# A change to a kernel

A Trainium2 kernel in raw Bass. Each change is traced through the code before it is run; then its result is given, and at the end why.

## The inputs

From the reference program:

~~~python
D_MODEL = 1024
BATCH = 1
SEQ = 256
DEPTH = 4
N_MIXERS = 3
N_CONV_LAYERS = (DEPTH + 2) // 3
N_LRU_LAYERS = (DEPTH + 1) // 3
N_MLA_LAYERS = DEPTH // 3
CONV_WIDTH = 3
LRU_WIDTH = 1280
LRU_BLOCKS = 10
LRU_BLOCK_W = LRU_WIDTH // LRU_BLOCKS
LRU_CONV_WIDTH = 4
LRU_C = 8.0
MLA_HEADS = 8
Q_LORA_RANK = 384
KV_LORA_RANK = 256
QK_NOPE_DIM = 128
QK_ROPE_DIM = 64
V_HEAD_DIM = 128
ROPE_THETA = 10000.0
Q_BLOCK = 128
D_FF = ((8 * D_MODEL // 3 + 255) // 256) * 256
NORM_EPS = 1e-6
DEPTH_2 = 2
GRID_W = 64
CTX_LEN = 256
N_MIXERS_2 = 2
N_ATT_LAYERS = (DEPTH_2 + 1) // 2
N_MLSTM_LAYERS = DEPTH_2 // 2
ATT_HEADS = 8
ATT_KV_HEADS = 2
ATT_GROUP = ATT_HEADS // ATT_KV_HEADS
ATT_HEAD_DIM = D_MODEL // ATT_HEADS
ROPE_PAIRS_PER_AXIS = ATT_HEAD_DIM // 4
MLSTM_HEADS = 4
MLSTM_V_DIM = D_MODEL // MLSTM_HEADS
MLSTM_QK_DIM = MLSTM_V_DIM // 2
MLSTM_CONV_W = 3
MLSTM_CHUNK = 64
D_FF_2 = 2816
N_MOD = 9
DEEPNORM_ALPHA = (2.0 * DEPTH_2) ** 0.25
LN_EPS = 1e-5
RMS_EPS = 1e-6
def setup_inputs(seed=0):
    out = dict(first_inputs(seed))
    for name, value in second_inputs(seed + 1).items():
        if name != "x":
            out[name + "_2"] = value
    return out
def setup_inputs(seed=0):
    import zlib
    import numpy as np
    out = dict(_drawn_inputs(seed))
    spreads = {}
    factors = {'lru_conv_b': 8.0,
     'lru_gate_a_b': 8.0,
     'lru_gate_x_b': 8.0,
     'mla_q_norm': 8.0,
     'mla_kv_norm': 8.0,
     'mla_qn_norm': 8.0,
     'mla_qr_norm': 8.0,
     'mla_kn_norm': 8.0,
     'mla_kr_norm': 8.0,
     'ctx_2': 5.026,
     'ada_b_2': 6.459,
     'att_q_gain_2': 25.854,
     'att_k_gain_2': 26.404,
     'ml_conv_w_2': 2.725,
     'ml_conv_b_2': 64.0,
     'ml_norm_g_2': 47.738}
    for name, (base, spread) in spreads.items():
        noise = np.random.default_rng([zlib.crc32(name.encode()), seed]).standard_normal(out[name].shape)
        drawn = base * np.exp(spread * noise) if base else spread * noise
        out[name] = __import__('jax').numpy.asarray(drawn.astype(out[name].dtype))
    for name, factor in factors.items():
        out[name] = (out[name] * factor).astype(out[name].dtype)
    return out
~~~

## The kernel

This version passes the check below. Parts that the changes do not touch are left out, as marked.

~~~python
from contextlib import ExitStack
import math
import numpy as np
import concourse.bass as bass
from concourse import mybir
P = 128
D = 1024
T = 256
T2 = 2 * T
KD = D // P
FF = 2816
KF = FF // P
# ... lines 13 to 15 left out
HEADS, ROPE, NOPE = 8, 64, 128
Q_RANK, KV_RANK = 384, 256
N_MOD = 9
# ... lines 19 to 23 left out
AHEAD = 3
FIRST_SPLITS = (2, 4, 6)
BANKS = 4
MOD_WIDTH = 512
MOD_GROUPS = DEPTH_2 * N_MOD * D // MOD_WIDTH
MOD_BODIES = MOD_GROUPS // DEPTH
MOD_SLOTS = 4
MOD_AFTER = {0: (0, 1), 1: (2,), 2: (3,), 3: ()}
# ... lines 32 to 58 left out
N_ML_CONST = 3 * P
class Product:
    def __init__(self, name, outs, ktiles, width, weights, row=0, cuts=None, per_chunk=1, cols=None,
                 readers=None, mods=None):
        self.name, self.outs, self.ktiles, self.width = name, outs, ktiles, width
        self.weights, self.row = weights, row
# ... lines 65 to 68 left out
        self.mods = mods
# ... lines 70 to 127 left out
class Tally:
    def __init__(self, engine, sem):
        self.engine, self.sem, self.n, self.i, self.per = engine, sem, 0, None, 0
    def at(self, n):
        return n if self.i is None else n + self.i * self.per
    def did(self, ins, by=1):
        ins.then_inc(self.sem, by)
        self.n += by
        return self.n
    def expect(self, by=1):
        self.n += by
        self.engine.wait_ge(self.sem, self.at(self.n))
        return self.n
    def need(self, n):
        if n > 0:
            self.engine.wait_ge(self.sem, self.at(n))
    def skip(self, n=1):
        self.n += n
    def link(self, ins):
        self.need(self.did(ins))
# ... lines 148 to 152 left out
def build_blocks(nc, dram, out):
    stages = plan()
    first_out, first_chunk, o, c = [], [], 0, 0
# ... lines 156 to 195 left out
    with ctx:
        def sem(name):
            return ctx.enter_context(nc.semaphore(name))
        place = [nc.sbuf_base + (-nc.sbuf_base) % 32]
        def sb(name, shape, dt=F32, at=None):
            where = place if at is None else at
            t = nc.alloc_sbuf_tensor_at(name, shape, dt, offset=where[0])
            size = 4
            for x in shape[1:]:
                size *= x
            where[0] += size + (-size) % 32
            assert where[0] <= nc.sbuf_usable_end, (name, where[0], nc.sbuf_usable_end)
            return t
# ... lines 209 to 217 left out
        mod_rows = silu[0:4, :, T:T2]
# ... lines 219 to 230 left out
        at = [region]
# ... lines 232 to 234 left out
        at = [region]
# ... lines 236 to 240 left out
        at = [region]
# ... lines 242 to 251 left out
        at = [region]
# ... lines 253 to 270 left out
        at = [region]
# ... lines 272 to 278 left out
        at = after_mla
# ... lines 280 to 284 left out
        at = [region]
        ml_const = sb("ml_const", [P, N_ML_CONST], F32, at)
        ml_pad = sb("ml_pad", [P, 2, T + 2], F32, at)
        ml_cv = sb("ml_cv", [P, 2, 2, T], F32, at)
        ml_q = sb("ml_q", [P, 4, T], F32, at)
        ml_k = sb("ml_k", [P, 4, T2], F32, at)
        ml_vt = sb("ml_vt", [P, 4, D], F32, at)
        ml_og = sb("ml_og", [P, KD, T], F32, at)
# ... lines 293 to 305 stand in the diff
        lo_split = sem("lo_split")
        part_used = sem("part_used")
        out_ready = sem("out_ready")
        read_dve = sem("read_dve")
        read_act = sem("read_act")
        operand_ready = sem("operand_ready")
# ... lines 312 to 316 left out
        mod_landed = [sem(f"mod_landed_{i}") for i in range(MOD_SLOTS)]
        mod_hi_split = sem("mod_hi_split")
        mod_lo_split = sem("mod_lo_split")
        mod_used = sem("mod_used")
        mod_rows_copied = sem("mod_rows_copied")
# ... lines 322 to 329 left out
        pe_ready = sem("pe_ready")
# ... lines 331 to 334 left out
        probs_ready = sem("probs_ready")
        probs_scaled = sem("probs_scaled")
        transposed = sem("transposed")
        turned = sem("turned")
# ... lines 339 to 344 stand in the diff
        stored = sem("stored")
        def const(name, n=None, rows=P):
            a = CONST_AT[name]
            return cst[0:rows, a:a + (n or CONST_SIZES[name])]
        def param(name, i=0, rows=P):
            a = PARAM_AT[name] + i
            return par[0:rows, a:a + 1]
        ones = const("ones")
# ... lines 353 to 356 left out
        def mla_norms():
            sel = [ma_const[0:32, P * n:P * n + P] for n in range(5)]
            one = [const("ident", rows=32)[:, r:r + 1].to_broadcast([32, P]) for r in range(16)]
            return ([(ma_q[:, h, :], h, False, param("qn_norm"), one[h]) for h in range(8)]
                    + [(ma_k[:, h, :], 8 + h, False, param("kn_norm"), one[8 + h]) for h in range(8)]
                    + [(ma_q[:, 8 + n, :], 16 + 2 * n, True, param("qr_norm"), sel[n]) for n in range(4)]
                    + [(ma_k[:, 8, :], 24, True, param("kr_norm"), sel[4])])
        def gqa_norms():
            one = [const("ident", rows=32)[:, r:r + 1].to_broadcast([32, P]) for r in range(16)]
            return ([(ga_q[:, h, :], h, False, param("att_q_gain"), one[h]) for h in range(8)]
# ... lines 367 to 369 left out
        def mla_units():
            units = []
            for h in range(HEADS):
                half = slice(64 * (h % 2), 64 * (h % 2) + 64)
                for i in range(2):
                    rows, keys = slice(i * P, i * P + P), (i + 1) * P
# ... lines 376 to 379 left out
        def gqa_units():
            units = []
            for h in range(HEADS):
                for i in range(4):
                    keys = slice(0, T2) if i < 2 else slice(T, T2)
                    units.append(([(ga_q[:, h, i * P:i * P + P], ga_k[:, h // 4, keys])],
# ... lines 386 to 396 left out
                groups.append(([(ga_vt[:, 2 + kt, v], kt, 0) for kt in range(2)],
                               x_hi[:, h, T:T2], x_lo[:, h, T:T2]))
            return groups
        def lat_keys(direction):
# ... lines 401 to 409 stand in the diff
            def small(dst, src):
                sp.dma_start(dst, src).then_inc(inputs_landed, 16)
            def load(k, j, i, iterations, per):
                s = stages[k]
                c = first_chunk[k] + j
# ... lines 415 to 419 left out
                if s.per_chunk > 1:
                    row, a = s.row + j, 0
                    step = per
                else:
                    row, a = s.row + tiles[0][0], tiles[0][1] * P
                    step = 4
                n = len(tiles) * P
                src = dram[s.weights][row if i is None else row + i * step, :, a:a + n]
                sp.dma_start(raw[:, c % SLOTS, 0:n], src).then_inc(landed[c % SLOTS], 16)
# ... lines 429 to 431 left out
            for k, s in enumerate(stages):
                start, count, per = bodies(k)
# ... lines 434 to 448 left out
        def _(pool):
# ... lines 450 to 453 left out
            pool.dma_start(ma_pos[:], dram["positions"].to_broadcast([P, T])).then_inc(consts_landed, 16)
# ... lines 455 to 457 left out
            pool.dma_start(ml_const[:], dram["ml_consts"]).then_inc(consts_landed, 16)
        @block.tensor
        def _(pe):
# ... lines 461 to 463 left out
            from_dve = Tally(pe, dve_ready)
# ... lines 465 to 511 left out
            def modulation(g, o, i):
                for j in MOD_AFTER[o]:
                    n = MOD_SLOTS * g + j + 1
                    pe.wait_ge(mod_lo_split, n if i is None else n + i * MOD_SLOTS)
# ... lines 516 to 521 left out
                    m.then_inc(mod_used, 1)
                if o == 3:
                    pe.wait_ge(mod_rows_copied, g + 1 if i is None else g + 1 + i)
# ... lines 525 to 587 left out
            def attention(units, groups):
                u0, g0 = cnt["u"], cnt["g"]
                def scores(u):
                    parts, keys, _ = units[u]
                    if u >= 2:
                        pe.wait_ge(probs_ready, u0 + u - 1)
                    for n, (q, kx) in enumerate(parts):
                        m = pe.matmul(ps[:, 4 + u % 2, 0:keys], q, kx, start=(n == 0), stop=(n == len(parts) - 1))
                    m.then_inc(scores_ready, 1)
                def turn(u):
                    keys = units[u][1]
# ... lines 599 to 605 left out
                def values(g):
                    pe.wait_ge(turned, u0 + 2 * g + 2)
                    if g >= 2:
                        pe.wait_ge(operand_ready, opnd.n + g - 1)
                    parts = groups[g][0]
                    for n, (v, kt, a) in enumerate(parts):
                        m = pe.matmul(ps[:, g % 2, a:T], v, so_pt[:, g % 2, kt, a:T], start=(n == 0),
                                      stop=(n == len(parts) - 1), skip_group_check=True)
                    m.then_inc(pv_done, 1)
                scores(0)
                for u in range(len(units)):
                    if u + 1 < len(units):
                        scores(u + 1)
                    if u % 2 == 0 and u >= 2:
                        values(u // 2 - 1)
                    turn(u)
                values(len(groups) - 1)
                cnt["u"] += len(units)
                cnt["g"] += len(groups)
            def mlstm():
                from_dve.expect()
                for t in range(4):
# ... lines 628 to 664 stand in the diff
            for k, s in enumerate(stages):
                if s.mods == 0:
                    from_dve.expect()
                opnd.n = operands_before[k] + FRESH[s.name]
                if s.name == "mla_uq":
# ... lines 670 to 696 left out
        def _(dve):
            step = Tally(dve, dve_step)
# ... lines 699 to 703 left out
            to_pe, from_pe = Tally(dve, dve_ready), Tally(dve, pe_ready)
            to_act, from_act = Tally(dve, for_act), Tally(dve, for_dve)
            head_sq, head_sq_used = Tally(dve, head_squares), Tally(dve, head_squares_used)
            region_done = Tally(dve, region_free)
            tallies = dict(step=step, opnd=opnd, silus=silus)
            link = step.link
            cnt = dict(u=0, g=0)
            split_to = [0]
            tt, ts, stt = dve.tensor_tensor, dve.tensor_scalar, dve.scalar_tensor_tensor
            def split(c, i=None, iterations=1, per=0):
                k, j = owner[c]
                n = len(stages[k].tiles_of(j)) * P
                slot = c % SLOTS
                dve.wait_ge(hi_split, linear(lambda x: x + 1, c, per, i, iterations))
                tt(w_lo[:, slot, 0:n], raw[:, slot, 0:n], w_hi[:, slot, 0:n].bitcast(F32),
                   ALU.subtract).then_inc(lo_split, 1)
            def split_ahead(k, o):
                last = min(first_chunk[k] + stages[k].chunk_of(o)[-1] + AHEAD, n_chunks - 1)
                while split_to[0] <= last:
# ... lines 723 to 732 stand in the diff
                       ALU.subtract).then_inc(mod_lo_split, 1)
            def arrived(k, o, i=None, iterations=1):
                g = first_out[k] + o
                dve.wait_ge(out_ready, linear(lambda x: x + 1, g, 4, i, iterations))
                s = stages[k]
# ... lines 738 to 742 left out
            def next_operand(o, gain, first=False):
                from_act.expect()
                opnd.did(stt(x_lo[:, o, 0:T], res[:, o, 0:T], gain, x_hi[:, o, 0:T].bitcast(F32),
                             ALU.mult, ALU.subtract))
                from_act.expect()
                if o == 0:
                    ins = dve.tensor_copy(acc[:, 0:T], silu[:, 0, 0:T])
                else:
                    ins = tt(acc[:, 0:T], acc[:, 0:T], silu[:, o % 2, 0:T], ALU.add)
# ... lines 752 to 774 left out
            def read_out(k, o, layer, i=None, iterations=1):
# ... lines 776 to 820 left out
                elif name == "mla_ukv":
                    dst = ma_k[:, o, :] if o < 8 else ma_v[:, o - 8, :]
# ... lines 823 to 849 left out
                elif name == "att_in":
                    dst = ga_q[:, o, :] if o < 8 else ga_k[:, o - 8, :] if o < 10 else ga_v[:, o - 10, :]
                    done_with(dve.tensor_copy(dst, bank))
                elif name == "ml_in":
                    if o == 0:
                        link(ts(ml_row[:, 0, :], bank[0:64, :], param("ml_bias_i", rows=64), None, ALU.add))
                        done_with(dve.tensor_copy(ml_row[:, 1, :], bank[64:P, :]))
                        link(ts(ml_row[:, 1, :], ml_row[:, 1, :], param("ml_bias_f", rows=64), None, ALU.add))
                    elif o < 9:
                        taps = [param("ml_conv_w", (o - 1) * 3 + j) for j in range(3)]
                        if o >= 3:
                            from_act.expect()
                        if o < 5:
                            done_with(dve.tensor_copy(ml_pad[:, 0, 1:T + 1], bank))
                            conv(ml_cv[:, o % 2, 0, :], lambda j: ml_pad[:, 0, j:j + T], taps, T,
                                 bias=param("ml_conv_b", o - 1), last=to_act.did)
                        else:
                            done_with(dve.tensor_copy(ml_pad[:, :, 1:T + 1], bank.rearrange("p (a t) -> p a t", a=2)))
                            conv(ml_cv[:, o % 2, :, :], lambda j: ml_pad[:, :, j:j + T], taps, T2,
# ... lines 869 to 874 stand in the diff
                s = stages[k]
                bank = arrived(k, o)
                w = s.width
                hs = halves(w)
                for a, b, v in hs:
                    gate = mod[:, layer, (2 + 3 * pos) * KD + o, v:v + 1]
                    ins = ts(prod[:, a:b], bank[:, a:b], gate, None, ALU.mult)
                    if b == w:
                        bank_read(k, o, ins)
                    else:
                        step.did(ins)
                link(stt(res[:, o, 0:w], res[:, o, 0:w], ALPHA, prod[:, 0:w], ALU.mult, ALU.add))
                if o == 0:
                    link(dve.tensor_copy(acc[:, 0:w], res[:, o, 0:w]))
                else:
                    ins = tt(acc[:, 0:w], acc[:, 0:w], res[:, o, 0:w], ALU.add)
# ... lines 891 to 893 left out
            def modulated(o, layer, pos, width):
                if o >= 2:
                    opnd.need(opnd.n - 1)
                for a, b, v in halves(width):
                    shift = mod[:, layer, 3 * pos * KD + o, v:v + 1]
                    scale = mod[:, layer, (3 * pos + 1) * KD + o, v:v + 1]
# ... lines 900 to 922 left out
            def log_sigmoid(x, t, n):
                link(stt(t[0], x, -1.0, x, ALU.mult, ALU.max))
                to_act.did(ts(t[0], t[0], -1.0, None, ALU.mult))
                from_act.expect()
                to_act.did(ts(t[2], t[1], 1.0, None, ALU.add))
                from_act.expect()
                link(stt(t[1], t[2], -1.0, t[1], ALU.add, ALU.subtract))
                link(dve.reciprocal(t[2], t[2]))
                link(tt(t[1], t[1], t[2], ALU.mult))
                link(tt(t[0], t[0], t[1], ALU.subtract))
                link(stt(x, x, 0.0, t[0], ALU.min, ALU.subtract))
# ... lines 934 to 969 left out
            def attention(units, groups, scale, masked):
                u0, g0 = cnt["u"], cnt["g"]
                def maximum(u):
                    keys, mask = units[u][1], units[u][2]
                    m = so_m[:, u % 2, :]
                    dve.wait_ge(scores_ready, u0 + u + 1)
                    src = ps[:, 4 + u % 2, 0:keys]
                    if u >= 2:
                        dve.wait_ge(probs_ready, u0 + u - 1)
                    if masked:
                        link(stt(so_s[:, u % 2, 0:keys], src, scale, mask, ALU.mult, ALU.add))
                        dve.tensor_reduce(m[:, 0:1], so_s[:, u % 2, 0:keys], AX.X, ALU.max,
                                          negate=True).then_inc(max_ready, 1)
                    else:
                        link(dve.tensor_reduce(m[:, 1:2], src, AX.X, ALU.max, negate=True))
                        ts(m[:, 0:1], m[:, 1:2], scale, None, ALU.mult).then_inc(max_ready, 1)
                def normalise(u):
                    keys = units[u][1]
                    dve.wait_ge(probs_ready, u0 + u + 1)
                    link(dve.reciprocal(so_m[:, u % 2, 3:4], so_m[:, u % 2, 2:3]))
                    p = so_p[:, u % 2, 0:keys]
                    ts(p, p, so_m[:, u % 2, 3:4], None, ALU.mult).then_inc(probs_scaled, 1)
# ... lines 992 to 997 left out
                        maximum(u + 1)
                    if u % 2 == 1 and u >= 3:
                        result(u // 2 - 1)
                    normalise(u)
# ... lines 1002 to 1014 stand in the diff
                        first = initial
                        for a in (T, 0):
                            d, s_, one = dst[rows, a:a + T], src[rows, a:a + T], r[3][rows, a:a + T]
                            if rev:
                                d, s_, one = d[:, ::-1], s_[:, ::-1], one[:, ::-1]
                            link(dve.tensor_tensor_scan(d, one, s_, first, ALU.mult, op))
                            end = a if rev else a + T - 1
                            first = dst[rows, end:end + 1]
                scan(r[4], r[1], 0.0, ALU.add)
                to_pe.did(tt(r[2], r[0], r[4], ALU.subtract))
# ... lines 1025 to 1072 stand in the diff
                        (to_act.did if v else step.did)(ins)
                    to_act.need(to_act.n)
                from_pe.skip(4)
                for h in range(4):
                    from_act.expect()
                    link(dve.reciprocal(ml_q[:, h, :], ml_q[:, h, :]))
                    for v in range(2):
                        n = 2 * h + v
                        x = ml_h[:, n, :]
                        link(tt(x, x, ml_q[:, h, :], ALU.mult))
                        link(stt(x, x, param("ml_norm_g", n), ml_og[:, n, :], ALU.mult, ALU.mult))
                        to_operand(x_hi[:, n, 0:T], x_lo[:, n, 0:T], x)
            def run(k, layer, pos):
                s = stages[k]
                count = sum(bodies(k, AHEAD)[:2]) if s.name in ("ffn_in", "ffn_in_2") else 0
                if s.mods is not None:
                    count = MOD_BODIES
                def one(o, i=None, iterations=1):
                    if s.readers[o] == "act":
                        return
                    if s.name in ("ffn_out_2", "att_out", "ml_out"):
                        delta(k, o, layer, pos)
                    else:
                        read_out(k, o, layer, i, iterations)
                o = 0
                if count:
                    split_ahead(k, 0)
                    assert split_to[0] == first_chunk[k] + AHEAD + 1
                    one(0)
                    split_ahead(k, 1)
                    one(1)
                    split_modulation(s, 1)
                    split_ahead(k, 2)
                    one(2)
                    split_modulation(s, 2)
                    split_ahead(k, 3)
                    one(3)
                    split_modulation(s, 3)
                    counts = dict(step=4, opnd=2, silus=2) if s.name == "ffn_in" else dict(step=2, opnd=2, silus=0)
                    with dve.Fori(0, count - 1) as i:
# ... lines 1113 to 1120 stand in the diff
                    split_to[0] += 4 * (count - 1)
                    o = 4 * count
                for o in range(o, s.outs):
                    split_ahead(k, o)
                    one(o)
                    split_modulation(s, o)
            def modulation(m):
                dve.wait_ge(mod_turned, (m + 1) * MOD_GROUPS // DEPTH_2)
                a = PARAM_AT["ada_b"] + 72 * m
                tt(mod[:, m], ps[:, 7, 0:144].rearrange("p (n v) -> p n v", v=2),
                   par[:, a:a + 72].unsqueeze(2).to_broadcast([P, 72, 2]), ALU.add).then_inc(mod_read, 1)
                dve.wait_ge(mod_read, m + 1)
                for q in range(3):
                    x = mod[:, m, (3 * q + 1) * KD:(3 * q + 2) * KD, :]
                    link(ts(x, x, 1.0, None, ALU.add))
                    if q != 1:
                        x = mod[:, m, (3 * q + 2) * KD:(3 * q + 3) * KD, :]
                        link(ts(x, x, 0.5, None, ALU.mult))
                for q in range(3):
# ... lines 1140 to 1142 left out
                    shift, scale = mod[:, m, 3 * q * KD:(3 * q + 1) * KD, :], mod[:, m, (3 * q + 1) * KD:(3 * q + 2) * KD, :]
# ... lines 1144 to 1236 left out
        def _(act):
            step = Tally(act, act_step)
# ... lines 1239 to 1241 left out
            to_pe, from_pe = Tally(act, act_ready), Tally(act, pe_ready)
            from_dve, to_dve = Tally(act, for_act), Tally(act, for_dve)
# ... lines 1244 to 1248 left out
            def split(c, i=None, iterations=1, per=0):
                k, j = owner[c]
                n = len(stages[k].tiles_of(j)) * P
                slot = c % SLOTS
                v = 16 * (c // SLOTS + 1)
                act.wait_ge(landed[slot], v if i is None else v + i * (16 * (per // SLOTS)))
                before = c - SLOTS
                if before >= 0:
                    v = linear(lambda x: done[x][1], before, per, i, iterations)
                    act.wait_ge(out_ready if done[before][0] == "out" else part_used, v)
                f(w_hi[:, slot, 0:n], raw[:, slot, 0:n], ACT.Copy).then_inc(hi_split, 1)
            def split_ahead(k, o):
                last = min(first_chunk[k] + stages[k].chunk_of(o)[-1] + AHEAD, n_chunks - 1)
                while split_to[0] <= last:
                    split(split_to[0])
                    split_to[0] += 1
            def mod_load(g, j, i=None):
                if g > 0:
                    n = MOD_SLOTS * (g - 1) + j + 1
                    act.wait_ge(mod_lo_split, n if i is None else n + i * MOD_SLOTS)
                src = MOD_SLOTS * g + j
                src = dram["w_ada"][src if i is None else src + i * MOD_SLOTS]
                act.dma_start(mod_w[:, 4 * j:4 * j + 4, T:T2],
                              src.rearrange("p (a b) -> p a b", b=T)).then_inc(mod_landed[j], 16)
            def mod_split(g, j, i=None):
                act.wait_ge(mod_landed[j], 16 * (g + 1) if i is None else 16 * (g + 1) + i * 16)
                if g > 0:
                    n = MOD_SLOTS * (g - 1) + j + 1
                    act.wait_ge(mod_used, n if i is None else n + i * MOD_SLOTS)
                rows = slice(4 * j, 4 * j + 4)
                f(mod_w_hi[:, rows, :], mod_w[:, rows, T:T2], ACT.Copy).then_inc(mod_hi_split, 1)
            def modulation(s, o, i=None):
# ... lines 1281 to 1303 stand in the diff
            def next_operand(o, gain):
                to_dve.did(f(x_hi[:, o, 0:T], res[:, o, 0:T], ACT.Identity, scale=gain))
                to_dve.did(f(silu[:, o % 2, 0:T], res[:, o, 0:T], ACT.Square))
            def modulated(o, layer, pos, w):
                for a, b, v in ((0, T, 0), (T, T2, 1))[:w // T]:
                    ins = f(x_hi[:, o, a:b], res[:, o, a:b], ACT.Identity,
                            bias=mod[:, layer, 3 * pos * KD + o, v:v + 1],
                            scale=mod[:, layer, (3 * pos + 1) * KD + o, v:v + 1])
                to_dve.did(ins)
            def read_out(k, o, i=None, iterations=1, layer=0):
# ... lines 1314 to 1316 left out
                if name == "ffn_in" and o % 2 == 0:
# ... lines 1318 to 1328 left out
                elif name == "lru_gate":
                    act.wait_ge(read_dve, freed[g][1])
                    to_dve.did(f(lr_g[:, o, :], lr_g[:, o, :], ACT.Gelu_apprx_tanh))
                elif name == "ml_in" and 1 <= o < 9:
                    from_dve.expect()
                    if o < 5:
# ... lines 1335 to 1340 stand in the diff
                    if name == "lru_gates":
                        n = o // 2
                        if o % 2 == 0:
                            ins = f(lr_r[:, n, :], bank, ACT.Sigmoid, bias=param("gate_a_b", n))
                        else:
                            ins = f(lr_i[:, n, :], bank, ACT.Sigmoid, bias=param("gate_x_b", n))
                    elif name == "ffn_in_2":
                        n = o // 2
                        if n >= 2 or i is not None:
# ... lines 1350 to 1354 left out
            def layer_norm(k, w, layer, pos):
                stat.skip()
                base = sq_used.n
                for o in range(KD):
                    from_dve.expect()
                    if o >= 2:
                        sq_used.need(base + o - 1)
# ... lines 1362 to 1366 left out
                def affine(o):
# ... lines 1368 to 1370 left out
                    return f(res[:, o, 0:w], res[:, o, 0:w], ACT.Identity, bias=param("ln_b", n),
                             scale=param("ln_g", n))
# ... lines 1373 to 1382 left out
            def log_sigmoid(t):
                from_dve.expect()
                to_dve.did(f(t[1], t[0], ACT.Exp))
                from_dve.expect()
                to_dve.did(f(t[0], t[2], ACT.Ln))
# ... lines 1388 to 1391 left out
            def head_norms(n, width):
                stat.expect()
                std.did(f(hn_rs[:, 0:width], ps[0:32, 4, 0:width], ACT.Sqrt, bias=const("eps", rows=32),
                          scale=const("row_scale", rows=32)))
                from_pe.skip(n)
            def attention(units, groups, scale, masked):
                u0, g0 = cnt["u"], cnt["g"]
                def weights(u):
                    keys = units[u][1]
                    m = so_m[:, u % 2, :]
                    act.wait_ge(max_ready, u0 + u + 1)
                    if u >= 2:
                        act.wait_ge(transposed, u0 + u - 1)
                    src = so_s[:, u % 2, 0:keys] if masked else ps[:, 4 + u % 2, 0:keys]
                    f(so_p[:, u % 2, 0:keys], src, ACT.Exp, bias=m[:, 0:1], scale=1.0 if masked else scale,
                      accum_out=m[:, 2:3]).then_inc(probs_ready, 1)
                def turn(u):
                    keys, g = units[u][1], u // 2
# ... lines 1410 to 1413 left out
                    f(so_pt[:, g % 2, 0:keys // P, a:a + P],
                      ps[:, 6 + u % 2, 0:keys].rearrange("p (k q) -> p k q", q=P), ACT.Copy).then_inc(turned, 1)
                weights(0)
                for u in range(len(units)):
                    if u + 1 < len(units):
                        weights(u + 1)
                    turn(u)
# ... lines 1421 to 1445 stand in the diff
                    for v in range(2):
                        ins = f(ml_sq(h, v), ml_h[:, 2 * h + v, :], ACT.Square)
# ... lines 1448 to 1454 stand in the diff
                if s.mods is not None:
                    count = MOD_BODIES - 1
                o = 0
                if count:
# ... lines 1459 to 1462 left out
                    with act.Fori(0, count - 1) as i:
                        silus.enter(i, 2 if s.name == "ffn_in" else 0)
                        for o in range(4, 8):
                            split(first_chunk[k] + o + AHEAD, i, count - 1, 4)
                            read_out(k, o, i, count - 1)
                            modulation(s, o, i)
                        silus.leave(count - 1)
                    split_to[0] += 4 * (count - 1)
                    o = 4 * count
# ... lines 1472 to 1575 left out
    inv = (10000.0 ** (-np.arange(0, ROPE, 2, dtype=np.float32) / ROPE)).astype(np.float32)
    put("inv_freq", inv[p % 32][:, None])
    scale = np.where(p < 16, 1.0 / NOPE, 1.0 / ROPE).astype(np.float32)
# ... lines 1579 to 1591 left out
    inv = (10000.0 ** (-np.arange(32, dtype=np.float32) / 32)).astype(np.float32)
# ... lines 1593 to 1628 left out
    for kind, at in ((0, 0), (2, 32), (1, 64), (3, 96)):
# ... lines 1630 to 1661 left out
    both = np.stack([a["c_2"].reshape(KD, P), a["c_ctx_2"].reshape(KD, P)], 0)
# ... lines 1663 to 1666 left out
def kernel(**inputs):
# ... lines 1668 to 1671 left out
    dram = {n: nc.dram_tensor(f"in_{n}", v.shape, mybir.dt.from_np(v.dtype), kind="ExternalInput").ap()
# ... lines 1673 to 1678 left out
~~~

## The check

Each version is built for the chip and then run in the instruction-level simulator with its race detector on. The run must end, and the outputs must be finite and agree with the reference within bounds. A version can fail by a data race, a semaphore race, a deadlock, NaN or inf, wrong values, a read of memory that it has not written, or a refusal by the build. The simulator fills memory that was never written with NaN and refuses most reads of bytes that still belong to an earlier tile.

## Change 1, to the kernel above

~~~diff
--- before.py
+++ after.py
@@ -293,13 +293,13 @@
         ml_row = sb("ml_row", [64, 5, T2], F32, at)
         ml_col = sb("ml_col", [P, 4, 64], F32, at)
         ml_den = sb("ml_den", [P, 2, T], F32, at)
-        ml_msk = sb("ml_msk", [P, 3 * P], F32, at)
+        ml_msk = sb("ml_msk", [P, 2, 3 * P], F32, at)
         shared = at[0]
         ml_v = sb("ml_v", [P, KD, T2], F32, at)
         at = [shared]
         ml_h = sb("ml_h", [P, KD, T], F32, at)
-        ml_e = sb("ml_e", [P, 4, T], F32, at)
-        ml_pt = sb("ml_pt", [P, 4, T], F32, at)
+        ml_e = sb("ml_e", [P, 2, 4, T], F32, at)
+        ml_pt = sb("ml_pt", [P, 2, 4, T], F32, at)
         ps = ctx.enter_context(nc.psum_tensor("ps", [P, 8, 512], F32))
         landed = [sem(f"weights_landed_{i}") for i in range(SLOTS)]
         hi_split = sem("hi_split")
@@ -339,6 +339,13 @@
         pv_done = sem("pv_done")
         head_squares = sem("head_squares")
         head_squares_used = sem("head_squares_used")
+        ml_scores_ready = sem("ml_scores_ready")
+        ml_rows_ready = sem("ml_rows_ready")
+        ml_masked_ready = sem("ml_masked_ready")
+        ml_decays_ready = sem("ml_decays_ready")
+        ml_weights_ready = sem("ml_weights_ready")
+        ml_values_ready = sem("ml_values_ready")
+        ml_values_read = sem("ml_values_read")
         for_act = sem("for_act")
         for_dve = sem("for_dve")
         result_ready = sem("result_ready")
@@ -401,9 +408,12 @@
             if direction == 0:
                 return [(2, 0, T, None), (3, 0, T, None), (0, 0, T, 0), (1, P, P, 0)]
             return [(2, 0, T, None), (3, 0, T, None), (1, 0, T, P), (0, 0, P, 2 * P)]
+        ml_steps = [(h, d) for h in range(4) for d in range(2)]
+        ML_ROWS, ML_NUM, ML_DEN = (4, 7), (5, 2), (6, 3)
+        ML_SUM, ML_SQ = (0, 1, 4, 7), (5, 2, 6, 3)
         def ml_sq(h, v):
             n = 2 * h + v
-            return ml_e[:, n, :] if n < 4 else ml_pt[:, n - 4, :]
+            return ml_e[:, n // 4, n % 4, :]
         block = ctx.enter_context(nc.Block())
         @block.sync
         def _(sp):
@@ -628,37 +638,50 @@
                     m = pe.transpose(ps[:, 4, 64 * t:64 * t + 64], ml_row[:, 2, t * P:t * P + P],
                                      const("ident", rows=64)[:, 0:64])
                 mine.did(m)
-                for h in range(4):
+                def scores(h):
                     if h:
-                        from_dve.expect()
+                        pe.wait_ge(ml_weights_ready, 2 * h)
                     for t in range(4):
                         m = pe.matmul(ps[:, t // 2, (t % 2) * T:(t % 2) * T + T], ml_k[:, h, t * P:t * P + P],
                                       ml_q[:, h, :], start=True, stop=True)
-                    mine.did(m)
-                    for d in range(2):
-                        from_dve.expect()
-                        row = const("ident", rows=64)[:, 32 * d + h:32 * d + h + 1].to_broadcast([64, P])
-                        pe.matmul(ps[:, 4, 0:T], row, ml_row[:, 3, 0:T], start=True, stop=True)
-                        mine.did(pe.matmul(ps[:, 4, T:T2], row, ml_row[:, 4, 0:T], start=True, stop=True))
-                        from_dve.expect()
-                        for vt in range(2):
-                            for n, (t, a, w, _) in enumerate(lat_keys(d)):
-                                pe.matmul(ps[:, 5, vt * T + a:vt * T + a + w],
-                                          ml_vt[:, t, (2 * h + vt) * P:(2 * h + vt) * P + P],
-                                          ml_pt[:, n, 0:w], start=(n == 0), stop=(n == 3), skip_group_check=True)
+                    m.then_inc(ml_scores_ready, 1)
+                def to_all(j, source, banks, at):
+                    h, d = ml_steps[j]
+                    row = const("ident", rows=64)[:, 32 * d + h:32 * d + h + 1].to_broadcast([64, P])
+                    return pe.matmul(ps[:, banks[j % 2], at:at + T], row, ml_row[:, source, 0:T],
+                                     start=True, stop=True)
+                from_dve.expect()
+                scores(0)
+                from_dve.expect()
+                for j in range(2):
+                    to_all(j, 1, ML_ROWS, 0).then_inc(ml_rows_ready, 1)
+                for j, (h, d) in enumerate(ml_steps):
+                    if j >= 2:
+                        pe.wait_ge(ml_values_read, j - 1)
+                    to_all(j, 4, ML_DEN, T)
+                    pe.wait_ge(ml_weights_ready, j + 1)
+                    for vt in range(2):
                         for n, (t, a, w, _) in enumerate(lat_keys(d)):
-                            m = pe.matmul(ps[:, 6, a:a + w], ones, ml_pt[:, n, 0:w], start=(n == 0), stop=(n == 3),
-                                          skip_group_check=True)
-                        mine.did(m)
+                            pe.matmul(ps[:, ML_NUM[j % 2], vt * T + a:vt * T + a + w],
+                                      ml_vt[:, t, (2 * h + vt) * P:(2 * h + vt) * P + P],
+                                      ml_pt[:, j % 2, n, 0:w], start=(n == 0), stop=(n == 3), skip_group_check=True)
+                    for n, (t, a, w, _) in enumerate(lat_keys(d)):
+                        m = pe.matmul(ps[:, ML_DEN[j % 2], a:a + w], ones, ml_pt[:, j % 2, n, 0:w], start=(n == 0),
+                                      stop=(n == 3), skip_group_check=True)
+                    m.then_inc(ml_values_ready, 1)
+                    if d == 1 and h < 3:
+                        scores(h + 1)
+                    if j + 2 < len(ml_steps):
+                        to_all(j + 2, 1, ML_ROWS, 0).then_inc(ml_rows_ready, 1)
                 for h in range(4):
-                    from_dve.expect()
+                    pe.wait_ge(ml_values_read, 2 * h + 2)
                     for v in range(2):
-                        m = pe.matmul(ps[:, h, 0:T], ones, ml_h[:, 2 * h + v, :], start=(v == 0), stop=(v == 1))
+                        m = pe.matmul(ps[:, ML_SUM[h], 0:T], ones, ml_h[:, 2 * h + v, :], start=(v == 0), stop=(v == 1))
                     mine.did(m)
                 for h in range(4):
                     from_act.expect()
                     for v in range(2):
-                        m = pe.matmul(ps[:, 4 + h, 0:T], ones, ml_sq(h, v), start=(v == 0),
+                        m = pe.matmul(ps[:, ML_SQ[h], 0:T], ones, ml_sq(h, v), start=(v == 0),
                                       stop=(v == 1))
                     mine.did(m)
             pe.wait_ge(inputs_landed, 48)
@@ -723,10 +746,11 @@
                     split(split_to[0])
                     split_to[0] += 1
             def split_modulation(s, o, i=None):
-                if s.mods is None or o // 4 >= MOD_BODIES or o % 4 == 0:
+                body, o = (o - 2) // 4, (o - 2) % 4
+                if s.mods is None or not 0 <= body < MOD_BODIES:
                     return
-                for j in MOD_AFTER[o % 4 - 1]:
-                    n = MOD_SLOTS * (s.mods + o // 4) + j + 1
+                for j in MOD_AFTER[o]:
+                    n = MOD_SLOTS * (s.mods + body) + j + 1
                     dve.wait_ge(mod_hi_split, n if i is None else n + i * MOD_SLOTS)
                     rows = slice(4 * j, 4 * j + 4)
                     tt(mod_w_lo[:, rows, :], mod_w[:, rows, T:T2], mod_w_hi[:, rows, :].bitcast(F32),
@@ -869,6 +893,12 @@
                                  bias=param("ml_conv_b", o - 1), last=to_act.did)
                     else:
                         done_with(dve.tensor_copy(ml_v[:, o - 9, :], bank))
+                        if o <= 10:
+                            from_act.expect()
+                        if o == 10:
+                            ml_log_forget()
+                        elif o == 13:
+                            ml_decay_rows()
             def halves(width):
                 return [(0, T, 0)] + ([(T, T2, 1)] if width == T2 else [])
             def delta(k, o, layer, pos):
@@ -1002,13 +1032,12 @@
                 result(len(groups) - 1)
                 cnt["u"] += len(units)
                 cnt["g"] += len(groups)
-            def mlstm():
-                for _ in range(2):
-                    from_act.expect()
-                link(ts(ml_q[:], ml_q[:], P ** -0.5, None, ALU.mult))
+            def ml_log_forget():
                 r = [ml_row[:, n, :] for n in range(5)]
                 log_sigmoid(r[1], [r[2], r[3], r[4]], T2)
                 link(dve.memset(r[3], 1.0))
+            def ml_decay_rows():
+                r = [ml_row[:, n, :] for n in range(5)]
                 def scan(dst, src, initial, op):
                     for lo, rev in ((0, False), (32, True)):
                         rows = slice(lo, lo + 32)
@@ -1025,48 +1054,64 @@
                 to_pe.need(to_pe.n)
                 scan(r[1], r[2], 0.0, ALU.max)
                 to_act.did(tt(r[4][:, 0:T], r[4][:, 0:T], r[1][:, 0:T], ALU.add))
+            def mlstm():
                 from_act.expect()
+                to_pe.did(ts(ml_q[:], ml_q[:], P ** -0.5, None, ALU.mult))
                 from_pe.skip(len_transposes(4 * KD))
                 from_pe.expect()
-                link(dve.tensor_copy(ml_col[:], ps[:, 4, 0:T].rearrange("p (t r) -> p t r", t=4)))
-                to_pe.did(dve.tensor_copy(r[3][:, 0:T], r[1][:, 0:T]))
+                to_pe.did(dve.tensor_copy(ml_col[:], ps[:, 4, 0:T].rearrange("p (t r) -> p t r", t=4)))
+                to_pe.need(to_pe.n)
+                def masked(j):
+                    dve.wait_ge(ml_rows_ready, j + 1)
+                    if j >= 2:
+                        dve.wait_ge(ml_decays_ready, j - 1)
+                    n = 0
+                    for t, a, w, m in lat_keys(ml_steps[j][1])[2:]:
+                        ins = tt(ml_msk[:, j % 2, n:n + w], ps[:, ML_ROWS[j % 2], a:a + w], ml_const[:, m:m + w],
+                                 ALU.add)
+                        n += w
+                    ins.then_inc(ml_masked_ready, 1)
+                def weights(j):
+                    h, d = ml_steps[j]
+                    dve.wait_ge(ml_scores_ready, h + 1)
+                    dve.wait_ge(ml_decays_ready, j + 1)
+                    if j >= 2:
+                        dve.wait_ge(ml_values_ready, j - 1)
+                    for n, (t, a, w, _) in enumerate(lat_keys(d)):
+                        at_ = (t % 2) * T + a
+                        ins = tt(ml_pt[:, j % 2, n, 0:w], ps[:, t // 2, at_:at_ + w], ml_e[:, j % 2, n, 0:w], ALU.mult)
+                    ins.then_inc(ml_weights_ready, 1)
+                def values(j):
+                    h, d = ml_steps[j]
+                    dve.wait_ge(ml_values_ready, j + 1)
+                    den, inv = ml_den[:, 0, :], ml_den[:, 1, :]
+                    link(dve.tensor_copy(den, ps[:, ML_DEN[j % 2], 0:T]))
+                    link(stt(inv, den, -1.0, den, ALU.mult, ALU.max))
+                    link(tt(inv, inv, ps[:, ML_DEN[j % 2], T:T2], ALU.max))
+                    link(dve.reciprocal(inv, inv))
+                    num = ps[:, ML_NUM[j % 2], :]
+                    if d == 0:
+                        step.did(tt(ml_h[:, 2 * h, :], num[:, 0:T], inv, ALU.mult))
+                        tt(ml_h[:, 2 * h + 1, :], num[:, T:T2], inv, ALU.mult).then_inc(ml_values_read, 1)
+                    else:
+                        step.did(tt(den, num[:, 0:T], inv, ALU.mult))
+                        step.did(tt(inv, num[:, T:T2], inv, ALU.mult))
+                        dve.wait_ge(ml_values_read, j)
+                        step.need(step.n)
+                        step.did(tt(ml_h[:, 2 * h, :], ml_h[:, 2 * h, :], den, ALU.add))
+                        tt(ml_h[:, 2 * h + 1, :], ml_h[:, 2 * h + 1, :], inv, ALU.add).then_inc(ml_values_read, 1)
+                    dve.wait_ge(ml_values_read, j + 1)
+                masked(0)
+                for j in range(len(ml_steps)):
+                    if j + 1 < len(ml_steps):
+                        masked(j + 1)
+                    weights(j)
+                    if j >= 1:
+                        values(j - 1)
+                values(len(ml_steps) - 1)
                 for h in range(4):
                     from_pe.expect()
-                    for d in range(2):
-                        from_pe.expect()
-                        keys = lat_keys(d)
-                        n = 0
-                        for t, a, w, m in keys[2:]:
-                            ins = tt(ml_msk[:, n:n + w], ps[:, 4, a:a + w], ml_const[:, m:m + w], ALU.add)
-                            (to_act.did if n else step.did)(ins)
-                            n += w
-                        from_act.expect()
-                        for n, (t, a, w, _) in enumerate(keys):
-                            at_ = (t % 2) * T + a
-                            ins = tt(ml_pt[:, n, 0:w], ps[:, t // 2, at_:at_ + w], ml_e[:, n, 0:w], ALU.mult)
-                            (to_pe.did if n == 3 else step.did)(ins)
-                        from_pe.expect()
-                        den, inv = ml_den[:, 0, :], ml_den[:, 1, :]
-                        link(dve.tensor_copy(den, ps[:, 6, 0:T]))
-                        link(stt(inv, den, -1.0, den, ALU.mult, ALU.max))
-                        link(tt(inv, inv, ps[:, 4, T:T2], ALU.max))
-                        link(dve.reciprocal(inv, inv))
-                        by = 1 if d == 0 else 2 if h < 3 else 4
-                        for v in range(2):
-                            dst, src = ml_h[:, 2 * h + v, :], ps[:, 5, v * T:v * T + T]
-                            if d == 0:
-                                ins = tt(dst, src, inv, ALU.mult)
-                            else:
-                                link(tt(den, src, inv, ALU.mult))
-                                ins = tt(dst, dst, den, ALU.add)
-                            if v == 1:
-                                to_pe.did(ins, by)
-                                to_pe.need(to_pe.n)
-                            else:
-                                link(ins)
-                for h in range(4):
-                    from_pe.expect()
-                    link(ts(ml_den[:, 0, :], ps[:, h, 0:T], 1.0 / (2 * P), None, ALU.mult))
+                    link(ts(ml_den[:, 0, :], ps[:, ML_SUM[h], 0:T], 1.0 / (2 * P), None, ALU.mult))
                     for v in range(2):
                         x = ml_h[:, 2 * h + v, :]
                         ins = tt(x, x, ml_den[:, 0, :], ALU.subtract)
@@ -1113,8 +1158,12 @@
                         for name, t in tallies.items():
                             t.enter(i, counts[name])
                         for o in range(4, 8):
-                            split(first_chunk[k] + o + AHEAD, i, count - 1, 4)
-                            one(o, i, count - 1)
+                            if s.name == "ffn_in":
+                                one(o, i, count - 1)
+                                split(first_chunk[k] + o + AHEAD, i, count - 1, 4)
+                            else:
+                                split(first_chunk[k] + o + AHEAD, i, count - 1, 4)
+                                one(o, i, count - 1)
                             split_modulation(s, o, i)
                         for t in tallies.values():
                             t.leave(count - 1)
@@ -1281,23 +1330,20 @@
                 if s.mods is None:
                     return
                 body, o = o // 4, o % 4
-                if 1 <= body <= MOD_BODIES:
+                if o == 3 and 1 <= body <= MOD_BODIES:
                     g = s.mods + body - 1
-                    if o == 0 and g + 1 < MOD_GROUPS:
-                        mod_load(g + 1, MOD_SLOTS - 1, i)
-                    elif o == 3:
-                        n = MOD_SLOTS * (g + 1)
-                        act.wait_ge(mod_used, n if i is None else n + i * MOD_SLOTS)
-                        f(mod_rows, ps[0:4, 6, :].rearrange("p (a b) -> p a b", b=T),
-                          ACT.Copy).then_inc(mod_rows_copied, 1)
-                if body < MOD_BODIES:
-                    g = s.mods + body
-                    if o >= 2 and g + 1 < MOD_GROUPS:
-                        for j in MOD_AFTER[o - 2]:
+                    n = MOD_SLOTS * (g + 1)
+                    act.wait_ge(mod_used, n if i is None else n + i * MOD_SLOTS)
+                    f(mod_rows, ps[0:4, 6, :].rearrange("p (a b) -> p a b", b=T),
+                      ACT.Copy).then_inc(mod_rows_copied, 1)
+                if 0 <= (4 * body + o - 3) // 4 < MOD_BODIES:
+                    g = s.mods + (4 * body + o - 3) // 4
+                    if g + 1 < MOD_GROUPS:
+                        for j in MOD_AFTER[(o - 3) % 4]:
                             mod_load(g + 1, j, i)
-                    if o >= 1:
-                        for j in MOD_AFTER[o - 1]:
-                            mod_split(g, j, i)
+                if body < MOD_BODIES and o >= 1:
+                    for j in MOD_AFTER[o - 1]:
+                        mod_split(s.mods + body, j, i)
             def deviation(dst, src, n, eps):
                 stat.expect()
                 std.did(f(dst, src, ACT.Sqrt, bias=eps, scale=1.0 / n))
@@ -1335,6 +1381,13 @@
                         to_dve.did(f(ml_q[:, o - 1, :], ml_cv[:, o % 2, 0, :], ACT.Silu))
                     else:
                         to_dve.did(f(ml_k[:, o - 5, :], ml_cv[:, o % 2, :, :].rearrange("p a t -> p (a t)"), ACT.Silu))
+                elif name == "ml_in" and o in (10, 13):
+                    r = [ml_row[:, n, :] for n in range(5)]
+                    if o == 10:
+                        log_sigmoid([r[2], r[3], r[4]])
+                    else:
+                        from_dve.expect()
+                        to_dve.did(f(r[4][:, 0:T], r[4][:, 0:T], ACT.Exp, scale=-1.0))
                 elif s.readers[o] == "act":
                     act.wait_ge(out_ready, linear(lambda x: x + 1, g, 4, i, iterations))
                     bank = ps[:, g % BANKS, 0:(s.cols[o] if s.cols else s.width)]
@@ -1421,25 +1474,19 @@
                 cnt["u"] += len(units)
                 cnt["g"] += len(groups)
             def mlstm():
-                r = [ml_row[:, n, :] for n in range(5)]
-                log_sigmoid([r[2], r[3], r[4]])
-                from_dve.expect()
-                to_dve.did(f(r[4][:, 0:T], r[4][:, 0:T], ACT.Exp, scale=-1.0))
                 from_pe.skip(1)
-                for h in range(4):
-                    from_pe.skip(1)
-                    for d in range(2):
-                        from_pe.skip(2)
-                        from_dve.expect()
-                        n_at = 0
-                        for n, (t, a, w, m) in enumerate(lat_keys(d)):
-                            if m is None:
-                                src = ps[:, 4, 0:T]
-                            else:
-                                src, n_at = ml_msk[:, n_at:n_at + w], n_at + w
-                            col = 32 * d + h
-                            ins = f(ml_e[:, n, 0:w], src, ACT.Exp, bias=ml_col[:, t, col:col + 1], scale=-1.0)
-                        to_dve.did(ins)
+                for j, (h, d) in enumerate(ml_steps):
+                    act.wait_ge(ml_masked_ready, j + 1)
+                    if j >= 2:
+                        act.wait_ge(ml_weights_ready, j - 1)
+                    n_at, col = 0, 32 * d + h
+                    for n, (t, a, w, m) in enumerate(lat_keys(d)):
+                        if m is None:
+                            src = ps[:, ML_ROWS[j % 2], 0:T]
+                        else:
+                            src, n_at = ml_msk[:, j % 2, n_at:n_at + w], n_at + w
+                        ins = f(ml_e[:, j % 2, n, 0:w], src, ACT.Exp, bias=ml_col[:, t, col:col + 1], scale=-1.0)
+                    ins.then_inc(ml_decays_ready, 1)
                 from_pe.skip(4)
                 for h in range(4):
                     from_dve.expect()
@@ -1448,7 +1495,7 @@
                     to_pe.did(ins)
                 for h in range(4):
                     from_pe.expect()
-                    to_dve.did(f(ml_q[:, h, :], ps[:, 4 + h, 0:T], ACT.Sqrt, bias=const("eps_ln"), scale=0.5 / P))
+                    to_dve.did(f(ml_q[:, h, :], ps[:, ML_SQ[h], 0:T], ACT.Sqrt, bias=const("eps_ln"), scale=0.5 / P))
             def run(k, layer):
                 s = stages[k]
                 count = sum(bodies(k, AHEAD)[:2]) if s.name in ("ffn_in", "ffn_in_2") else 0
~~~

### Trace

1. The hunks in order.
- SBUF: `ml_msk`, `ml_e` and `ml_pt` become two-deep.
- Seven new semaphores, `ml_scores_ready` to `ml_values_read`.
- Helpers: `ml_steps`, bank pairs ROWS (4,7), NUM (5,2), DEN (6,3), SUM (0,1,4,7), SQ (5,2,6,3). `ml_sq` now lies wholly in `ml_e`.
- PE `mlstm`: pipelined over 8 steps. The decay row comes from `ml_row` 1 instead of the copy in 3.
- DVE `split_modulation`: shifted by one output.
- DVE `ml_in`: log-forget moves to o=10, the scans to o=13.
- DVE `mlstm`: split into `masked`, `weights`, `values`.
- DVE `run`: in `ffn_in`, `one` goes before `split`.
- ACT: `modulation` loads shift, `ml_in` gains work at o=10 and 13, `mlstm` uses the new semaphores.

2. Space. The ml region holds, in bytes per partition: const 1536, pad 2080, cv 4096, q 4096, k 8192, vt 16384, og 8192, row 10240, col 1024, den 2048, msk 3072, which is 60960. The overlay is h 8192 + e 8192 + pt 8192 = 24576, against 16384 for `ml_v`. The region ends at 85536, which is 9728 more than before. The start of `region` and the sizes of the other regions are left out, so no total can be formed.

3. Does the modulation shift keep one split per slot?
- DVE: o=2 gives body 0, j=0,1; o=3 gives j=2; o=4 gives j=3. o=1 gives body -1 and returns.
- The loop has 8 trips. At i=7, o=4 is body 7 j=3, and o=6,7 are body 8 j=0,1,2. The tail o=36 gives (34)//4=8, j=3, and o=38 gives body 9 and returns. All 36 splits of the stage are made in order.
- ACT: `mod_split` stays at o=1,2,3. The DVE wait on `mod_hi_split` at o=2,3,4 follows it.

4. ACT loads. o=3 gives (0)//4=0, j=0,1 of g+1. o=4 gives `(0-3)%4`=1, j=2. o=5 gives j=3. The ACT loop has 7 trips, bodies 1 to 7. At i=6, o=7 loads mods+2+6 = mods+8, at most 35. After the loop o=35,36,37 load mods+9, skipped for mods=27 by `g + 1 < MOD_GROUPS`. Could ACT at o=5 block for ever on `mod_lo_split` 4? DVE makes it after `one(4)`, whose ACT part is already issued, so it arrives. The PE call site is left out. The ACT copy at o=3 of the next body, waiting on `mod_used` 4(g+1), is consistent with use at outputs 4 to 7, where j=3 is ready after output 4.

5. `ffn_in` swap. Before the loop chunks 0 to 6 are split. `one(4)` needs chunk 4 only, then chunk 7 is split. Eight trips of four reach chunk 38, matching `split_to` = 7+32 = 39. The slot is protected by `hi_split`, which ACT gives after `out_ready` of c-SLOTS.

6. Counted waits in `ml_in`. ACT gives 8 for o=1..8. DVE takes six at o=3..8 and two at o=9,10, replacing the two removed from `mlstm`. At o=10 both sides have two exchanges. At o=13 DVE signals, ACT answers, and DVE takes it at the top of `mlstm`. DVE has passed `arrived(10)` before it waits for ACT, and ACT at o=10 has already split ahead, so there is no cycle. `ml_row` was filled at o=0 through `link`.

7. PE against DVE counts. DVE gives: `r[2]`, scaled `ml_q`, `ml_col`. PE expects three: before the transposes, before `scores(0)`, before `to_all`. The PE's `mine` is 1+4+4. DVE takes 1, takes 4, skips 4. ACT skips 1, skips 4, takes 4. These agree. The exponential in `r[4]` reaches PE through DVE's `from_act.expect()` before the `ml_q` scaling.

8. First trips. PE fills bank 4 (rows 1) and bank 7 (rows 2). DVE: `masked(0)`, `masked(1)`, `weights(0)` on scores 1 and decays 1. PE j=0: DEN bank 6, NUM bank 5, `ml_values_ready` 1, then `to_all(2)` into bank 4. Is bank 4 still being read? `ml_weights_ready` 1 follows `ml_decays_ready` 1, which follows `ml_masked_ready` 1, so both readers are finished. DVE j=1: `masked(2)` on rows 3, `weights(1)`, `values(0)`. PE j=1 then `scores(1)` after weights 2, so banks 0,1 are free. PE j=2 waits for `ml_values_read` 1, which `values(0)` gave.

9. Middle and last. j=4: `ml_pt` slot 0 waits for values 3, `ml_e` slot 0 for weights 3, `ml_msk` slot 0 for decays 3; each is the use two steps back. j=7: no further rows. `scores` is not called because h=3. `values(7)` gives 8, and the sums wait for 2,4,6,8. DVE never waits for a PE step that needs a later DVE step.

10. Zero regions. In DEN, `to_all` writes T:T2, then the first ones-matmul has `start=True`. Only bits are cleared, not data, as the Trainium skill's PSUM page says, so the gate row survives. The `n==0` matmul covers all T columns before any narrower one adds. NUM's second half starts after the first half is complete.

11. DVE `values` with d=1: one op reads `inv` into `den`, the next writes `inv` in place with no wait between. This is a write after a read on one engine. The Trainium skill's PSUM page calls the VectorE queue strict FIFO, which by itself does not settle how the detector judges this pair. The additions then follow `step.need(step.n)`.

12. Banks 2 and 3 are new in the step loop. Do old `ml_in` readers still hold them? PE writes bank 3 at j=1 after `ml_weights_ready` 1, which follows an ACT instruction queued after its `ml_in` reads; DVE's reads are earlier too. Overlay: `ml_e` and `ml_h` are written after `ml_rows_ready`, which follows the transposes of `ml_v` on PE.

13. Exit. SQ reads by ACT are in banks 5,2,6,3, while `ml_out` writes banks 0 to 3. Could its first output start once operand 0 is ready, while ACT still has h=1 (bank 2) or h=3 (bank 3) to read? Before, these reads were in banks 4 to 7. The first bank of `ml_out` depends on `plan()`, and the PE operand waits are left out, so printed lines neither show the clash nor close it. It stays the chief risk.

14. Weighing. Every printed exchange balances and every reused bank or slot has a wait two steps back. The riskiest new access that closes is `to_all(j + 2, 1, ML_ROWS, 0)`, closed by `pe.wait_ge(ml_weights_ready, j + 1)`. Step 13 would be a data race and step 2 a build refusal; neither follows from the printed lines. The forecast is a pass, with those reservations.

Verdict before the run: it passes the check (chance of passing: 62 in 100).

### Result

The version failed with a data race.

~~~text
PsumBankConflict: PSUM bank conflict (core 0): PE WRITE(ps) and the earlier Activation READ(ps) both use PSUM bank 3, partitions 0-31, and nothing orders them: the earlier instruction is Activation instruction #1714 and engine PE is only synchronized with Activation instructions through #1711.
Prior Instruction I-23121 : ACT Activation wait:S[pe_ready]>=69 out=[dt.float32@ml_q_114_set+768:[[1024, 128], [1, 256]]] in=[dt.float32@ps_set+1536:[[4096, 128], [1, 256]], dt.float32@cst_62_set+512:[[517, 128], [1, 1]], 0.00390625, 0] func=ActivationFunctionType.Sqrt  update:S[for_dve]++1
Current Instruction I-12922 :  PE Matmult wait:S[operand_ready]>=324 out=[dt.float32@ps_set+1536:[[4096, 128], [1, 256]]] in=[dt.float32r@x_hi_53_set:[[4096, 128], [1, 256]], dt.float32r@w_hi_50_set+2048:[[4096, 128], [1, 128]]] start_tensor_calc=True stop_tensor_calc=False tile_size=(128, 128) tile_position=(0, 0) 
~~~

## Trying a fix

Step 13 found it: `ML_SQ[3]` puts the h=3 `Sqrt`, Activation #1714, in bank 3, where the PE matmul starts after `operand_ready` 324, ordered only through #1711, likely h=0. The repair reads bank 3 at h=0 and bank 2 at h=1.

~~~diff
--- before.py
+++ after.py
@@ -411,5 +411,5 @@
         ml_steps = [(h, d) for h in range(4) for d in range(2)]
         ML_ROWS, ML_NUM, ML_DEN = (4, 7), (5, 2), (6, 3)
-        ML_SUM, ML_SQ = (0, 1, 4, 7), (5, 2, 6, 3)
+        ML_SUM, ML_SQ = (0, 1, 4, 7), (3, 2, 5, 6)
         def ml_sq(h, v):
             n = 2 * h + v
~~~

Operand 0 follows the h=0 `Sqrt` through DVE, so the bank 3 read is ordered before the matmul. Bank 2 likely comes three outputs later, after every operand was awaited. The same four banks are only permuted, and PE has waited for `ml_values_read` 8 before the first square product, so no count or space changes. The remaining risk is a fault further on that this stop hid, which is moderate. Chance of passing: 85 in 100.

The patched version passed the check.

The pass confirms that the new order cures the fault: bank 3's square root is now the one operand 0 waits for. It adds no wait, and it was not run on a chip. The banks still overlap those of `g % BANKS`, so the cure depends on the bank of the first output: it holds for bank 3, the one in the message, but a first output in bank 2 would meet the h=1 read, which operand 0 does not cover. The forecast's "three outputs later, after every operand was awaited" rests on left-out PE lines.

## Why change 1 failed

Two engines that use one PSUM bank in the same 32-partition quadrant need an order between them; the check's message reports a read and a write there that have none. DVE publishes operand 0 after its `from_act.expect()` for h=0, so that operand vouches for one square root of four. Before the change the banks `4 + h` were disjoint from `g % BANKS` with `BANKS = 4`.

A run on a chip could give wrong values. The Trainium skill's PSUM page makes simultaneous access to one bank and quadrant a `PSUM_COLLISION` with wrong reads, and an early matmul could also overwrite the variance (not run).

The trace in hindsight. Step 13 found the right place and named bank 3 with h=3, but left it open, and step 14 forecast a pass. It said that the missing PE operand waits kept the clash from being shown. The printed DVE loop settles how much those waits can give: `from_act.expect()` for h comes before `to_operand(x_hi[:, n, 0:T], ...)`, so a wait for operand 0 covers no later square root.

Provided that the first output awaits every operand before the second starts, which left-out PE lines decide, two of the four possible starting banks, 2 and 3, were exposed, a risk that deserved more weight than 62 for a pass.

Step 14's claim that every reused bank has a wait is false for bank 3, as the message shows, and contradicts step 13.

To carry over. When PSUM banks are reassigned, compare each late read or write by another engine with the banks of the next stage's outputs, and check which of them the wait before the first matmul really covers.
